# A change to a kernel

A Trainium2 kernel in Tile. Each change is traced through the code before it is run; then its result is given, and at the end why.

## The inputs

From the reference program:

~~~python
D_MODEL = 1024
BATCH = 1
SEQ = 2048
DEPTH = 1
DEC_BATCH = 1
DEC_SEQ = 256
PAST_LEN = 128
MIX_WIDTH = D_MODEL
MLA_HEADS = 8
QK_NOPE_DIM = 64
QK_ROPE_DIM = 32
V_HEAD_DIM = 64
Q_LORA_RANK = 256
KV_LORA_RANK = 128
KV_A_DIM = KV_LORA_RANK + QK_ROPE_DIM
QK_HEAD_DIM = QK_NOPE_DIM + QK_ROPE_DIM
MLA_WIDTH = MLA_HEADS * V_HEAD_DIM
ROPE_THETA = 10000.0
Q_BLOCK = 128
SSD_HEADS = 8
SSD_HEAD_DIM = 64
SSD_WIDTH = SSD_HEADS * SSD_HEAD_DIM
SSD_GROUPS = 2
HEADS_PER_GROUP = SSD_HEADS // SSD_GROUPS
D_STATE = 128
D_CONV = 5
CHUNK = 128
CONV_DIM = SSD_WIDTH + 2 * SSD_GROUPS * D_STATE
D_IN_PROJ = Q_LORA_RANK + KV_A_DIM + SSD_WIDTH + CONV_DIM + 2 * SSD_HEADS
IN_SPLITS = [Q_LORA_RANK,
             Q_LORA_RANK + KV_A_DIM,
             Q_LORA_RANK + KV_A_DIM + SSD_WIDTH,
             Q_LORA_RANK + KV_A_DIM + SSD_WIDTH + CONV_DIM]
D_FF = -(-8 * D_MODEL // (3 * 256)) * 256
EPS = 1e-6
kernel_name = 'hymba_mla_ssd_bidir_encoder'
~~~

The reference program's inputs, by name, type and shape:

~~~text
x_prompt: float32 [1, 2048, 1024]
x_sample: float32 [1, 256, 1024]
attn_norm_g: float32 [1, 1024]
w_in: float32 [1, 1024, 1968]
q_a_norm_g: float32 [1, 256]
w_q_b: float32 [1, 256, 768]
kv_a_norm_g: float32 [1, 128]
w_kv_b: float32 [1, 128, 1024]
conv_w: float32 [1, 5, 1024]
conv_b: float32 [1, 1024]
dt_bias: float32 [1, 2, 8]
a_log: float32 [1, 2, 8]
d_skip: float32 [1, 8]
ssd_norm_g: float32 [1, 512]
attn_out_norm_g: float32 [1, 512]
w_out: float32 [1, 1024, 1024]
ffn_norm_g: float32 [1, 1024]
w_gate: float32 [1, 1024, 2816]
w_up: float32 [1, 1024, 2816]
w_down: float32 [1, 2816, 1024]
final_norm_g: float32 [1024]
~~~

## The kernel

This version passes the check below. Parts that the changes do not touch are left out, as marked.

~~~python
import math
from collections import deque
from contextlib import ExitStack
import numpy as np
import concourse.bass as bass
import concourse.tile as tile
from concourse import mybir
from concourse._compat import with_exitstack
F32 = mybir.dt.float32
F32R = mybir.dt.float32r
I32 = mybir.dt.int32
AF = mybir.ActivationFunctionType
# ... lines 13 to 15 left out
DRAM = bass.MemoryType.DRAM
P = 128
D = 1024
KD = D // P
NH = 8
NOPE, ROPE, VD = 64, 32, 64
QKD = NOPE + ROPE
QL, KVL = 256, 128
SH, SP, NG, NST = 8, 64, 2, 128
SW = SH * SP
# ... lines 26 to 28 left out
NF = FF // P
# ... lines 30 to 35 left out
def hymba_kernel(ctx: ExitStack, tc: tile.TileContext, io, seqs, dbg=None):
    nc = tc.nc
    T = sum(x.shape[0] for x, _ in seqs)
    NT = T // P
    tile_src, tile_dst, tile_pos, seq_tiles = [], [], [], []
    for x, y in seqs:
        first = len(tile_src)
        n = x.shape[0] // P
        seq_tiles.append((first, n))
        for i in range(n):
            tile_src.append(x[i * P:(i + 1) * P, :])
            tile_dst.append(y[i * P:(i + 1) * P, :])
            tile_pos.append(i)
    def blocks(size):
        out = []
        for first, n in seq_tiles:
            for i in range(0, n, size):
                out.append((first + i, min(size, n - i)))
# ... lines 54 to 56 left out
    base = ctx.enter_context(tc.tile_pool(name="base", bufs=1))
    mixer = ExitStack()
    const = mixer.enter_context(tc.tile_pool(name="const", bufs=1))
    dram = ctx.enter_context(tc.tile_pool(name="dram", bufs=1, space=DRAM))
    later = []
    def cload(name, shape, src, pool=const, now=False):
        t = pool.tile(shape, F32, name=name)
        later.append(lambda: nc.sync.dma_start(t, src))
        if now:
            later.pop()()
        return t
    ident = cload("ident", [P, P], io["c_mats"][:, 0, :], base, True)
    g_attn = cload("g_attn", [P, KD], io["attn_norm_g"], now=True)
    cm = cload("cm", [P, 5, P], io["c_mats"][:, 1:, :])
    m_le, m_gt, m_ge, m_lt, m_one = (cm[:, i, :] for i in range(5))
    g_ffn = cload("g_ffn", [P, KD], io["ffn_norm_g"], base)
    g_q = cload("g_q", [P, 2], io["q_a_norm_g"])
    g_kv = cload("g_kv", [P, 1], io["kv_a_norm_g"])
    cw = cload("cw", [P, KD, NTAP], io["conv_w"])
    cb = cload("cb", [P, KD], io["conv_b"])
    rows = cload("rows", [P, 40], io["c_rows"].to_broadcast([P, 40]))
    dtb, alog, dskip = rows[:, 0:16], rows[:, 16:32], rows[:, 32:40]
    dtall = const.tile([P, NT, 16], F32, name="dtall")
# ... lines 80 to 86 stand in the diff
    d_off = dram.tile([4, 2 * NT, SH, P], F32, name="d_off")
    d_x2 = [dram.tile([P, D], F32, name=f"d_x2{i}") for i in range(NT)]
    def f(t):
        return t.bitcast(F32)
    def pool(stack, name, bufs, **kw):
        return stack.enter_context(tc.tile_pool(name=name, bufs=bufs, reuse_waits="tile", **kw))
    def mm3(ps, wh, wl, xh, xl, start, stop):
        nc.tensor.matmul(ps, wh, xh, start=start, stop=False)
        nc.tensor.matmul(ps, wh, xl, start=False, stop=False)
        nc.tensor.matmul(ps, wl, xh, start=False, stop=stop)
    def split_w(hi, lo, raw, eng="pool"):
        if eng == "pool":
            nc.gpsimd.tensor_scalar(hi, raw, 1.0, 0.0, op0=ALU.mult, op1=ALU.add)
        elif eng == "act":
            nc.scalar.activation(hi, raw, AF.Copy)
        else:
            nc.vector.tensor_copy(hi, raw)
        nc.vector.tensor_tensor(lo, raw, f(hi), op=ALU.subtract)
    def split_ps(hi, lo, ps, g=None):
        if g is None:
            nc.scalar.activation(hi, ps, AF.Copy)
            nc.vector.tensor_tensor(lo, ps, f(hi), op=ALU.subtract)
        else:
            nc.scalar.activation(hi, ps, AF.Copy, scale=g)
            nc.vector.scalar_tensor_tensor(lo, ps, g, f(hi), op0=ALU.mult, op1=ALU.subtract)
    def rsqrt(pool, ss, n, width, name):
        ms = pool.tile([P, n], F32, name="rs_ms", tag="rs_ms")
        y = pool.tile([P, n], F32, name="rs_y", tag="rs_y")
        u = pool.tile([P, n], F32, name="rs_u", tag="rs_u")
        nc.vector.tensor_scalar(ms, ss, 1.0 / width, EPS, op0=ALU.mult, op1=ALU.add)
        nc.vector.tensor_scalar(y.bitcast(I32), ms.bitcast(I32), -0.5, MAGIC, op0=ALU.mult, op1=ALU.add)
        for _ in range(3):
            nc.vector.scalar_tensor_tensor(u, y, -0.5, y, op0=ALU.mult, op1=ALU.mult)
            nc.vector.tensor_tensor(u, u, ms, op=ALU.mult)
            nc.vector.scalar_tensor_tensor(y, u, 1.5, y, op0=ALU.add, op1=ALU.mult)
        return y
    banks = pool(ctx, "banks", 1, space=PSUM)
    cycles = {"m": ["ma", "mb"], "t": ["ta", "ta", "tb"]}
    def bank(tag):
        if tag in cycles:
            cycles[tag].append(cycles[tag].pop(0))
            tag = cycles[tag][-1]
        return banks.tile([P, 512], F32, name=f"bank_{tag}", tag=tag, bufs={"ma": 2, "mb": 2, "ta": 2, "tb": 1, "o": 1}[tag])
    hpool = ExitStack()
    hp = pool(hpool, "h", 2, side="right")
    with ExitStack() as ph:
# ... lines 133 to 135 left out
        sb = pool(ph, "a_sb", 2)
# ... lines 137 to 141 left out
        def load_w(dst_hi, dst_lo, src, n):
            raw = sb.tile([P, 2, 512], F32, name="raw", tag="kq", bufs=5)
# ... lines 144 to 146 left out
        def x_rows(t0, nt, room=None):
            ss = sb.tile([P, nt], F32, name="ss", tag="ss")
# ... lines 149 to 168 left out
        def rope(src, nh, pos, name):
# ... lines 170 to 176 left out
            nc.gpsimd.tensor_tensor(a, v, cosb, op=ALU.mult)
            nc.gpsimd.tensor_tensor(b, v, sinb, op=ALU.mult)
            nc.gpsimd.tensor_tensor(v[:, :, 0, :], a[:, :, 0, :], b[:, :, 1, :], op=ALU.subtract)
            nc.gpsimd.tensor_tensor(v[:, :, 1, :], a[:, :, 1, :], b[:, :, 0, :], op=ALU.add)
        def latent(t0, i, hT, ssl):
            hT, c = hT[i // 2], slice(i % 2 * P, (i % 2 + 1) * P)
            ps = bank("m")
            for k in range(KD):
                mm3(ps[:, :WA], hT[:, 0, k, c], hT[:, 1, k, c], wa[:, 0, k, :], wa[:, 1, k, :], k == 0, k == KD - 1)
            lat = sb.tile([P, WA], F32, name="lat", tag="lat", bufs=4)
            nc.scalar.activation(lat, ps[:, :WA], AF.Copy)
            junk2 = sb.tile([P, QL], F32, name="junk2", tag="junk2", bufs=1)
            nc.scalar.activation(junk2, lat[:, :QL], AF.Square, accum_out=ssl[:, 0, i:i + 1])
            nc.scalar.activation(junk2[:, :KVL], lat[:, QL:QL + KVL], AF.Square, accum_out=ssl[:, 1, i:i + 1])
            nc.vector.tensor_copy(dtall[:, t0 + i, :], lat[:, QL + KVL + ROPE:])
            rope(lat[:, QL + KVL:QL + KVL + ROPE].rearrange("p (h r) -> p h r", h=1), 1, tile_pos[t0 + i], "k")
            return lat
        def gate(t0, i, hT):
            hT, c = hT[i // 2], slice(i % 2 * P, (i % 2 + 1) * P)
            ps = bank("m")
            for k in range(KD):
                mm3(ps, hT[:, 0, k, c], hT[:, 1, k, c], wz[:, 0, k, :], wz[:, 1, k, :], k == 0, k == KD - 1)
            z = sb.tile([P, SW], F32, name="z", tag="z")
            nc.scalar.activation(z, ps, AF.Silu)
            nc.sync.dma_start(d_z[t0 + i], z)
        def latent_turn(t0, nt, lats, ssl):
            n = nt * P
            rq = rsqrt(sb, ssl[:, 0, :], nt, QL, "q")
            rk = rsqrt(sb, ssl[:, 1, :], nt, KVL, "k")
            for i in range(nt):
                nc.vector.tensor_scalar(lats[i][:, :QL], lats[i][:, :QL], rq[:, i:i + 1], None, op0=ALU.mult)
                nc.vector.tensor_scalar(lats[i][:, QL:QL + KVL], lats[i][:, QL:QL + KVL], rk[:, i:i + 1], None, op0=ALU.mult)
            lT = sb.tile([P, 2, 3, 512], F32R, name="lT", tag="lT", bufs=1)
            for j in (2, 0, 1):
                ps = bank("t")
                for i in range(nt):
                    nc.tensor.transpose(ps[:, i * P:(i + 1) * P], lats[i][:, j * P:(j + 1) * P], ident)
                split_ps(lT[:, 0, j, :n], lT[:, 1, j, :n], ps[:, :n], g_q[:, j:j + 1] if j < 2 else g_kv[:, 0:1])
            ps = bank("t")
            for i in range(nt):
# ... lines 217 to 223 stand in the diff
            ps = bank("m")
            c = slice(p * P, (p + 1) * P)
            mm3(ps[:, :n], wk[:, 0, 0, c], wk[:, 1, 0, c], lT[:, 0, 2, :n], lT[:, 1, 2, :n], True, True)
            ks = sb.tile([P, 2, 512], F32R, name="kq", tag="kq", bufs=5)
            split_ps(ks[:, 0, :n], ks[:, 1, :n], ps[:, :n])
            nc.sync.dma_start(d_k[p][:, :, t0 * P:t0 * P + n], f(ks)[:, :, :n])
        def vals(t0, i, lT):
            c = slice(i * P, (i + 1) * P)
            ps = bank("m")
            mm3(ps, lT[:, 0, 2, c], lT[:, 1, 2, c], wk[:, 0, 1, :], wk[:, 1, 1, :], True, True)
# ... lines 234 to 237 left out
        def queries(t0, i, lT, qs):
            c = slice(i * P, (i + 1) * P)
            q = sb.tile([P, NH, QKD], F32, name="q", tag="q", bufs=4)
            for j in range(2):
                ps = bank("m")
                s = slice(j * 384, (j + 1) * 384)
                for k in range(2):
                    mm3(ps[:, :384], lT[:, 0, k, c], lT[:, 1, k, c], wq[:, 0, k, s], wq[:, 1, k, s], k == 0, k == 1)
                nc.scalar.activation(q[:, j * 4:(j + 1) * 4, :], ps[:, :384].rearrange("p (h d) -> p h d", h=4), AF.Copy, scale=SCALE)
            rope(q[:, :, NOPE:], NH, tile_pos[t0 + i], "q")
            qs[i] = q
        def query_turn(t0, nt, qs, h):
            n = nt * P
            ps = bank("t")
            for i in range(nt):
                nc.tensor.transpose(ps[:QKD, i * P:(i + 1) * P], qs[i][:, h, :], ident)
            qst = sb.tile([P, 2, 512], F32R, name="kq", tag="kq", bufs=5)[:QKD]
            split_ps(qst[:, 0, :n], qst[:, 1, :n], ps[:QKD, :n])
            nc.sync.dma_start(d_q[h][:, :, t0 * P:t0 * P + n], f(qst)[:, :, :n])
        def load_pair(w, src, n, k):
            load_w(w[:, 0, k:k + 2, :], w[:, 1, k:k + 2, :], src[:, k:k + 2, :], n)
        def load_rest():
            for k in range(0, KD, 2):
                load_pair(wz, io["w_z"], SW, k)
            load_w(wk[:, 0], wk[:, 1], io["w_kv"], 512)
            for j in range(2):
                s = slice(j * 384, (j + 1) * 384)
                load_w(wq[:, 0, :, s], wq[:, 1, :, s], io["w_q"][:, :, s], 384)
        bl = blocks(4)[::-1]
        with tc.manual_schedule(engines={mybir.EngineType.DVE}):
            room = sb.tile([P, 3, D], F32, name="room", tag="lT", bufs=1) if bl[0][1] < 4 else None
            xs, hT = x_rows(*bl[0], room), new_hT(bl[0][1])
            for k in range(0, KD, 2):
                load_pair(wa, io["w_a"], WA, k)
                x_turn(xs, bl[0][1], hT, k)
                x_turn(xs, bl[0][1], hT, k + 1)
        load_rest()
        for job in later:
            job()
        todo = deque()
        for b, (t0, nt) in enumerate(bl):
# ... lines 279 to 284 stand in the diff
            for i in range(nt):
                lats.append(latent(t0, i, hT, ssl))
                for _ in range(4 if i else 0):
                    if todo:
                        todo.popleft()()
            while todo:
                todo.popleft()()
            if nxt:
                for j, t in enumerate(hT):
                    nc.sync.dma_start(d_hT[t0 + 2 * j], f(t))
                xs = x_rows(*nxt)
            gates = deque(lambda i=i: gate(t0, i, hT) for i in range(nt))
            for i in range(nt // 2 if b else nt):
                gates.popleft()()
            lT = latent_turn(t0, nt, lats, ssl)
            qs = {}
            work = [lambda i=i: queries(t0, i, lT, qs) for i in range(nt)]
            work += [lambda p=p: keys(t0, nt, lT, p) for p in range(NH // 2)]
            work += [lambda i=i: vals(t0, i, lT) for i in range(nt)]
            if nxt:
                while gates:
                    gates.popleft()()
                hT = new_hT(nxt[1])
                turns = [lambda k=k: x_turn(xs, nxt[1], hT, k) for k in range(KD)]
            else:
                turns = []
                work[nt + 2:nt + 2] = gates
            for i, job in enumerate(work):
                job()
                if i < len(turns):
                    turns[i]()
            for job in turns[len(work):]:
                job()
            todo.extend(lambda h=h, t0=t0, nt=nt, qs=qs: query_turn(t0, nt, qs, h) for h in range(NH))
        while todo:
            todo.popleft()()
    dpool = pool(mixer, "decays", 1)
    dfs, dtd, dec, dts, coarse, fine, off = (dpool.tile([P, 2, NT, SH], F32, name=m) for m in ("dfs", "dtd", "dec", "dts", "coarse", "fine", "off"))
    dsplit = dpool.tile([P, 2, NT, SH], F32, name="dsplit")
    av = dpool.tile([P, 16], F32, name="av")
    with ExitStack() as ph:
        st = pool(ph, "b_st", 2)
        wps = [pool(ph, f"b_w{i}", 1) for i in range(3)]
        wx = [wps[(j + 4) // 5].tile([P, 2, KD, P], F32R, name=f"wx{j}") for j in range(KD)]
        def soften():
# ... lines 330 to 332 left out
            nc.vector.tensor_scalar(av, av, -1.0, None, op0=ALU.mult)
            u, e, s, s2, w = (t.rearrange("p d c h -> p (d c h)").rearrange("p (c h) -> p c h", h=16) for t in (dfs, dtd, dec, coarse, fine))
            nc.vector.tensor_tensor(u, dtall, bc(dtb), op=ALU.add)
            nc.vector.tensor_scalar(e, u, -1.0, None, op0=ALU.mult)
            nc.vector.tensor_tensor(e, e, u, op=ALU.min)
            nc.scalar.activation(e, e, AF.Exp)
            nc.vector.tensor_scalar(s, e, 2.0, None, op0=ALU.add)
            nc.vector.reciprocal(s, s)
            nc.vector.tensor_tensor(s, s, e, op=ALU.mult)
            nc.vector.tensor_tensor(s2, s, s, op=ALU.mult)
            nc.vector.tensor_scalar(w, s2, 2.0 / 17, None, op0=ALU.mult)
            for c in (15, 13, 11, 9, 7, 5, 3):
                nc.vector.scalar_tensor_tensor(w, w, 2.0 / c, s2, op0=ALU.add, op1=ALU.mult)
            nc.vector.scalar_tensor_tensor(w, w, 2.0, s, op0=ALU.add, op1=ALU.mult)
            nc.vector.scalar_tensor_tensor(u, u, 0.0, w, op0=ALU.max, op1=ALU.add)
            da = e
            nc.vector.tensor_tensor(da, u, bc(av), op=ALU.mult)
            for d in range(2):
                nc.vector.tensor_copy(dts[:, d], u[:, :, d * SH:(d + 1) * SH])
                nc.vector.tensor_copy(dsplit[:, d], da[:, :, d * SH:(d + 1) * SH])
            nc.vector.tensor_scalar(coarse, dsplit, GRID, None, op0=ALU.add)
            nc.vector.tensor_scalar(coarse, coarse, -GRID, None, op0=ALU.add)
            nc.vector.tensor_tensor(fine, dsplit, coarse, op=ALU.subtract)
# ... lines 356 to 361 stand in the diff
        bl = blocks(BT)
        n = BT * P
        starts = {a for a, _ in seq_tiles}
        X, Y, H = {}, {}, {}
        def load_h(b):
            t0, nt = bl[b]
            H[b] = hp.tile([P, 2, KD, n], F32R, name="hT", tag="hT")
            nc.sync.dma_start(f(H[b]), d_hT[t0])
        H.update(enumerate(hT))
        for j in range(KD):
            raw = st.tile([P, KD, P], F32, name="rawx", tag="rawx")
            nc.sync.dma_start(raw, io["w_x"][:, j])
            c = slice(j * P, (j + 1) * P)
# ... lines 375 to 381 stand in the diff
                for k in range(KD):
                    mm3(ps[:, jj, :], wx[j + jj][:, 0, k, :], wx[j + jj][:, 1, k, :], H[b][:, 0, k, :], H[b][:, 1, k, :], k == 0, k == KD - 1)
            nc.scalar.activation(X[b][:, j:j + 2, 2:n + 2], ps, AF.Copy)
        def last(b):
            return b + 1 == len(bl) or bl[b + 1][0] in starts
        def halo(b, j):
            c = slice(j, j + 2)
            if bl[b][0] in starts:
                nc.gpsimd.memset(X[b][:, c, 0:2], 0.0)
            else:
                nc.scalar.activation(X[b][:, c, 0:2], X[b - 1][:, c, n:n + 2], AF.Copy)
                nc.scalar.activation(X[b - 1][:, c, n + 2:n + 4], X[b][:, c, 2:4], AF.Copy)
            if last(b):
                nc.gpsimd.memset(X[b][:, c, n + 2:n + 4], 0.0)
        def conv(b, j):
            t0, nt = bl[b]
            if j == 0:
                Y[b] = sb.tile([P, KD, n], F32, name="Y", tag="Y")
            x, y = X[b], Y[b]
            for j in (j, j + 1):
                nc.scalar.activation(y[:, j, :], x[:, j, 0:n], AF.Identity, bias=cb[:, j:j + 1], scale=cw[:, j, 0:1])
                for t in range(1, NTAP):
                    nc.vector.scalar_tensor_tensor(y[:, j, :], x[:, j, t:t + n], cw[:, j, t:t + 1], y[:, j, :], op0=ALU.mult, op1=ALU.add)
            if j == KD - 1:
# ... lines 406 to 415 left out
        for d, m in enumerate((m_gt, m_lt)):
            nc.vector.tensor_scalar(never[:, d], m, -2.0 ** 100, None, op0=ALU.mult)
        for d in range(2):
            r = mp.tile([P, SH, P], F32R, name=f"rows{d}")
            o = mp.tile([P, P], F32R, name=f"offs{d}")
            raw = sb.tile([P, SH + 1, P], F32, name="rk", tag="Y")
# ... lines 422 to 425 left out
        def load_rows(c):
            for d in range(2):
                r, o = fix[d]
                for q in range(3):
                    at = (0, 8, 32)[q]
                    nc.sync.dma_start(f(r)[at:at + SH], d_cum[q, d * NT + c, :SH * SH * P].rearrange("(h x l) -> h x l", h=SH, l=P))
                for q in range(4):
                    at = (16, 24, 40, 48)[q]
# ... lines 434 to 490 left out
        def scan(c, y, w, xs, bt, yo, xd):
# ... lines 492 to 496 left out
            old = state["s"]
            if old is not None:
                po = bank("tb")
# ... lines 500 to 502 left out
                to = mp.tile([P, SH, SP], F32, name="to", tag="to")
                nc.vector.tensor_tensor(to, po.rearrange("p (h d) -> p h d", h=SH), hb(dfs, 0, c), op=ALU.mult)
                nc.gpsimd.tensor_tensor(yo, yo, to, op=ALU.add)
            for d in range(2):
                po = bank("tb")
# ... lines 508 to 510 left out
                ns = sb.tile([P, SW], F32, name=f"ns{d}", tag=f"ns{d}")
# ... lines 512 to 541 left out
        for b in range(nb + 2):
            parts = {}
            if 0 <= b - 2 < nb:
                t0, nt = bl[b - 2]
                ys = [Y[b - 2][:, :, i * P:(i + 1) * P] for i in range(nt)]
            else:
                nt, ys = 0, []
# ... lines 549 to 574 left out
    mla = {}
    for t0, nt in blocks(4):
        t = mpool.tile([P, nt, SW], F32, name=f"mla{t0}")
        mla.update({t0 + i: t[:, i:i + 1, :] for i in range(nt)})
        mla[t0, nt] = t
    HF = NF // 2
    d_B = {m: dram.tile([P, HF, 512], F32, name=f"d_B{m}") for m in (4, 5, 6, 7)}
    def block_sums():
        for j in range(HF):
            top, low = (op.tile([P, D], F32, name="o", tag="o") for _ in range(2))
            nc.sync.dma_start(top, io["w_down"][j])
            nc.sync.dma_start(low, io["w_down"][j + HF])
            yield
            b11, b12, b21, b22 = top[:, :512], top[:, 512:], low[:, :512], low[:, 512:]
            for m, out, x, y in ((5, b11, b12, b11), (7, b12, b22, b12), (6, b22, b22, b11), (4, b21, b21, b22)):
                nc.gpsimd.tensor_tensor(out, x, y, op=ALU.subtract)
                yield
                nc.sync.dma_start(d_B[m][:, j], out)
    G = 3
    W = G * P
    assert NT % (2 * G) == 0
    order = [c for c, _ in falling(1)]
    parts = [(order[i:i + G], order[i + G:i + 2 * G]) for i in range(0, NT, 2 * G)]
    kv0 = pool(mixer, "c_kv0", 1)
    small = pool(mixer, "d_s", 2)
    w0p = pool(mixer, "d_w0", 1)
    ends = {a + m - 1 for a, m in seq_tiles}
    bst, wo, mix = {}, {}, {}
    def load_wo(k, home):
        wo[k] = home.tile([P, 2, D], F32R, name=f"wo{k}")
        raw = op.tile([P, D], F32, name="o", tag="o")
        nc.sync.dma_start(raw, io["w_out"][:, k, :])
        split_w(wo[k][:, 0], wo[k][:, 1], raw, "pool" if k % 2 else "act")
    def mix_tiles():
        a = kv0.tile([P, 9, SW], F32, name="mixk", tag="k")
        b = kv0.tile([P, NT * P], F32, name="mixv", tag="v")
        mix["y"], mix["z"], mix["sc"] = ([a[:, i, :] for i in r] for r in ((0, 1, 2), (3, 4), (5, 6)))
        mix["g"] = a[:, 7], a[:, 8]
        mix["nsb"], mix["to"] = ([b[:, i * SW:(i + 1) * SW] for i in r] for r in ((0, 1), (2,)))
        mix["ct"] = [b[:, 3 * SW + i * NG * P:3 * SW + (i + 1) * NG * P] for i in range(2)]
        nc.sync.dma_start(mix["g"][0], io["mix_g"][:, :SW].to_broadcast([P, SW]))
        nc.sync.dma_start(mix["g"][1], io["mix_g"][:, SW:].to_broadcast([P, SW]))
    def nxt(name):
        mix[name].append(mix[name].pop(0))
        return mix[name][-1]
    def hbd(a, c):
# ... lines 621 to 666 stand in the diff
                held.append(turn.popleft()())
                if not hold:
                    release()
            while len(prod) > LAG or (prod and not more):
                prod.popleft()()
                if not more:
# ... lines 673 to 685 stand in the diff
            nc.sync.dma_start(f(v), d_v[:, h, :].rearrange("(t p) d -> p t d", p=P))
            return k, v
        def block(h, k, v, t0, nt, s0, sn):
            n = nt * P
# ... lines 690 to 704 stand in the diff
                mm3(ps[:, :m * P], q[:, 0, c], q[:, 1, c], k[:, 0, kk], k[:, 1, kk], True, True)
                nc.vector.tensor_reduce(mx[:, j:j + 1], ps[:, :m * P], axis=AX.X, op=ALU.max, negate=nch == 1)
                return ps
# ... lines 708 to 720 stand in the diff
                    if j == min(1, nch - 1):
                        release()
                        while tail:
                            tail.popleft()()
                    if 2 <= j < nch - 1 or j == 2 == nch - 1:
                        step()
                if nch == 1:
                    step()
                    weight(i, 0, pss[0], mx[:, 0:1])
                    step()
                    continue
                nc.vector.tensor_reduce(mx[:, nch:nch + 1], mx[:, :nch], axis=AX.X, op=ALU.max, negate=True)
                bias = mx[:, nch:nch + 1]
                for j in range(nch - 1):
                    if j < 2:
                        step()
                    weight(i, j, pss[j], bias)
                tail.append(lambda i=i, ps=pss[-1], bias=bias: weight(i, nch - 1, ps, bias))
                step(hold=True)
            po = [None]
            def turned(kt):
# ... lines 742 to 747 stand in the diff
            def product(kt, pT):
                if kt == 0:
                    po[0] = bank("o")
                nc.tensor.matmul(po[0][:, :n], v[:, s0 + kt, :], pT[:, 0, :n], start=kt == 0, stop=False)
                nc.tensor.matmul(po[0][:, :n], v[:, s0 + kt, :], pT[:, 1, :n], start=False, stop=kt == sn - 1)
                if kt == sn - 1:
                    finish()
            def finish():
                ot = lp.tile([P, 512], F32, name="ot", tag="ot")
                nc.scalar.activation(ot[:, :n], po[0][:, :n], AF.Copy)
                late.append((count[0] + 2, lambda: turned_back(ot)))
            def turned_back(ot):
                ri = sb.tile([P, 4, 1], F32, name="ri", tag="ri")
                if nch > 1:
                    nc.vector.tensor_reduce(ri[:, :nt], rs[:, :nt], axis=AX.X, op=ALU.add)
                    nc.vector.reciprocal(ri[:, :nt], ri[:, :nt])
                else:
                    nc.vector.reciprocal(ri[:, :nt], rs[:, :nt])
                ps = bank("t").rearrange("p (i t d) -> p i t d", i=4, t=2)
                for i in range(nt):
                    nc.tensor.transpose(ps[:, i], ot[:, i * P:(i + 1) * P], ident)
                lo = sb.tile([P, 4, VD], F32, name="lo", tag="lo", bufs=1)
                nc.scalar.activation(lo[:, :nt], ps[:, :nt, 1, :], AF.Copy)
                nc.vector.tensor_tensor(lo[:, :nt], ps[:, :nt, 0, :], lo[:, :nt], op=ALU.add)
                nc.gpsimd.tensor_tensor(mla[t0, nt][:, :, h * VD:(h + 1) * VD], lo[:, :nt], ri[:, :nt].to_broadcast([P, nt, VD]), op=ALU.mult)
            for kt in range(sn):
                turn.append(lambda kt=kt: turned(kt))
        work = [(h, s0 + o, min(4, sn - o), s0, sn) for h in range(NH) for s0, sn in seq_tiles for o in list(range(0, sn, 4))[::-1 if h == NH - 1 else 1]]
        heads = {}
        def next_block():
            h, *rest = work.pop(0)
            if h not in heads:
                heads[h] = load_head(h)
            block(h, *heads[h], *rest)
# ... lines 782 to 803 stand in the diff
                step()
    hbs = [pool(ctx, "e_hb0", 1, side="right")]
    H, first_xs = {}, {}
    def columns_of(s, half, xs):
        h = hbs[half].tile([P, KD, W], F32, name=f"hB{half}", tag="hB")
        for k in range(KD):
            ps = bank(("tb", "o")[k % 2])
            for i in range(G):
                nc.tensor.transpose(ps[:, i * P:(i + 1) * P], xs[i][:, k * P:(k + 1) * P], ident)
            nc.scalar.activation(h[:, k, :], ps[:, :W], AF.Copy, scale=g_ffn[:, k:k + 1])
# ... lines 814 to 820 stand in the diff
            for part, src in enumerate((mla[c][:, 0, :], y)):
                ps = bank("t").rearrange("p (k n) -> p k n", k=4)
                for k in range(4):
                    nc.tensor.transpose(ps[:, k, :], src[:, k * P:(k + 1) * P], ident)
                split_ps(mT[:, 0, part * 4:part * 4 + 4, :], mT[:, 1, part * 4:part * 4 + 4, :], ps)
            return mT
        def project(c, mT):
            xt = mp.tile([P, D], F32, name="xr", tag="xr")
            nc.sync.dma_start(xt, tile_src[c])
            for half in range(2):
                s = slice(half * 512, (half + 1) * 512)
                ps = bank("m")
                for k in range(KD):
                    mm3(ps, mT[:, 0, k, :], mT[:, 1, k, :], wo[k][:, 0, s], wo[k][:, 1, s], k == 0, k == KD - 1)
                nc.vector.tensor_tensor(xt[:, s], ps, xt[:, s], op=ALU.add)
            nc.sync.dma_start(d_x2[c], xt)
            if c in order[:2 * G]:
                xn = op.tile([P, D], F32, name="o", tag="o")
                ss = sb.tile([P, 1], F32, name="ss5", tag="ss5")
                nc.scalar.activation(xn, xt, AF.Square, accum_out=ss)
                r = rsqrt(sb, ss, 1, D, "g")
                nc.vector.tensor_scalar(xn, xt, r, None, op0=ALU.mult)
                first_xs[c] = xn
            if c == order[G]:
# ... lines 845 to 851 stand in the diff
            if 0 <= i - 2 < NT:
                mTs[i - 2] = turned(order[i - 2], ys.pop(i - 2))
            if 0 <= i - 3 < NT:
                project(order[i - 3], mTs.pop(i - 3))
    mixer.close()
    HK = KD // 2
    hbs.append(pool(ctx, "e_hb1", 1, side="right"))
    MS = (1, 2, 6, 5, 3, 7, 4)
    d_A = {(m, s): dram.tile([P, HF, G, P], F32, name=f"d_A{m}_{s}") for m in MS for s in range(len(parts))}
    with ExitStack() as ph:
        rp = pool(ph, "e_raw", 3)
        u1 = pool(ph, "e_u1", 1)
        wp = pool(ph, "e_w", 8)
        up = pool(ph, "e_u", 1)
        tp = pool(ph, "e_t", 2)
        gp = pool(ph, "e_g", 1)
        sb = pool(ph, "e_sb", 2)
        def normed(tiles):
            xs = []
            for c in tiles:
                if c in first_xs:
                    xs.append(first_xs.pop(c))
                    continue
                xt = op.tile([P, D], F32, name="o", tag="o")
                nc.sync.dma_start(xt, d_x2[c])
                ss = sb.tile([P, 3], F32, name="ss3", tag="ss3")
                for half in range(2):
                    junk = tp.tile([P, 512], F32, name="junk4", tag="S1")
                    nc.scalar.activation(junk, xt[:, half * 512:(half + 1) * 512], AF.Square, accum_out=ss[:, half:half + 1])
                nc.vector.tensor_tensor(ss[:, 2:3], ss[:, 0:1], ss[:, 1:2], op=ALU.add)
                r = rsqrt(sb, ss[:, 2:3], 1, D, "f")
                nc.vector.tensor_scalar(xt, xt, r[:, 0:1], None, op0=ALU.mult)
                xs.append(xt)
# ... lines 885 to 887 left out
        def split(dst, src):
            nc.scalar.activation(dst[:, 0], src, AF.Copy)
            nc.vector.tensor_tensor(dst[:, 1], src, f(dst)[:, 0], op=ALU.subtract)
# ... lines 891 to 915 left out
        def weights(s, j, m, u):
            if m == 1:
                raw = rp.tile([P, 2, KD, P], F32, name="rawf", tag="rawf")
                nc.sync.dma_start(raw, io["w_gu"][u, :, j::HF])
                raws[u] = raw, None
            raw, s1 = raws[u]
# ... lines 922 to 950 left out
        X, Z, V, C = {}, {}, {}, {}
        def new(name, bufs=1):
            return gp.tile([P, W], F32, name=name, tag=name, bufs=bufs)
        def taken(name, u, ps):
# ... lines 955 to 1013 left out
        for i, (s, j, m, u) in enumerate(groups):
# ... lines 1015 to 1017 left out
            if s + 1 < len(parts) and u:
                if m == 1 and j in (4, 7):
                    turned(s + 1, (j - 4) // 3)
                if j == HF - 1 and m in (1, 2, 5, 3, 7, 4):
# ... lines 1022 to 1024 left out
    with ExitStack() as ph:
        rp = pool(ph, "f_raw", 4)
        ap = pool(ph, "f_a", 2)
        pool(ph, "f_pad", 1).tile([P, 16], F32, name="pad")
        wp = pool(ph, "f_w", 16)
        cp = pool(ph, "f_c", 1)
        gp = pool(ph, "f_g", 1)
        sb = pool(ph, "f_sb", 2)
        gf = gp.tile([P, D], F32, name="gf")
        nc.sync.dma_start(gf, io["final_norm_g"].to_broadcast([P, D]))
        acc = {}
        B = {1: (0, 0), 2: (1, 0), 3: (1, 1)}
        def columns(m, j):
            raw = rp.tile([P, 512], F32, name="rawd", tag="rawd")
            if m in B:
                i, half = B[m]
                nc.sync.dma_start(raw, io["w_down"][j + i * HF, :, half * 512:(half + 1) * 512])
            else:
                nc.sync.dma_start(raw, d_B[m][:, j])
            w = wp.tile([P, 2, 512], F32R, name="wd", tag="wd")
            nc.scalar.activation(w[:, 0], raw, AF.Copy)
            nc.vector.tensor_tensor(w[:, 1], raw, f(w)[:, 0], op=ALU.subtract)
            return w
        n_a = [0]
        def operand(m, s, t):
# ... lines 1050 to 1059 stand in the diff
            nc.scalar.activation(junk, y, AF.Square, accum_out=sst)
            r = rsqrt(sb, sst, 1, D, "o")
            nc.vector.scalar_tensor_tensor(y, y, r, gf, op0=ALU.mult, op1=ALU.mult)
            nc.sync.dma_start(tile_dst[c], y)
        def add(out, ps, x):
            nc.vector.tensor_tensor(out, ps, x, op=ALU.add)
        L, R = slice(0, 512), slice(512, 1024)
        AHEAD = 5
        work = [(m, s, t) for m in (1, 6, 5, 7, 3, 4, 2) for s in range(len(parts)) for t in range(G)]
        n_m = len(parts) * G
        cols = {m: [] for m, _, _ in work}
        def prepare(m, upto):
# ... lines 1072 to 1089 stand in the diff
            y0, y1 = acc[lo[t]], acc[hi[t]]
            if m == 1:
                nc.scalar.activation(y0[:, L], ps, AF.Copy)
            elif m == 6:
                add(y1[:, L], ps, y0[:, L])
            elif m == 5:
                add(y0[:, R], ps, y1[:, L])
            elif m == 7:
                add(y1[:, R], ps, y0[:, R])
                add(y1[:, L], ps, y1[:, L])
            elif m == 3:
                add(y0[:, R], ps, y0[:, R])
                for c in (hi[t], lo[t]):
                    xt = op.tile([P, D], F32, name="o", tag="o")
                    nc.sync.dma_start(xt, d_x2[c])
                    nc.vector.tensor_tensor(acc[c], acc[c], xt, op=ALU.add)
            elif m == 4:
                add(y1[:, L], ps, y1[:, L])
                finish(hi[t], y1)
            else:
                add(y0[:, L], ps, y0[:, L])
                finish(lo[t], y0)
def layout(inputs):
# ... lines 1113 to 1119 left out
    cuts = np.cumsum([0, QL, KVL + ROPE, SW, CONVD, 2 * SH])
    out["w_a"] = kp(np.concatenate([w[:, :cuts[2]], w[:, cuts[4]:]], axis=1))
    out["w_z"] = kp(w[:, cuts[2]:cuts[3]])
    out["w_x"] = kp(w[:, cuts[3]:cuts[4]]).reshape(P, KD, KD, P).transpose(0, 2, 1, 3)
# ... lines 1124 to 1126 left out
    out["w_out"] = kp(a["w_out"][0])
    gu = np.stack([a["w_gate"][0], a["w_up"][0]])
    out["w_gu"] = gu.reshape(2, KD, P, NF, P).transpose(0, 2, 3, 1, 4)
    out["w_down"] = a["w_down"][0].reshape(NF, P, D)
    def cols(g):
# ... lines 1132 to 1148 left out
    for q, at in enumerate((16, 24, 40, 48)):
# ... lines 1150 to 1168 left out
~~~

## The check

Each version is built for the chip and then run in the instruction-level simulator with its race detector on. The run must end, and the outputs must be finite and agree with the reference within bounds. A version can fail by a data race, a semaphore race, a deadlock, NaN or inf, wrong values, a read of memory that it has not written, or a refusal by the build. The simulator fills memory that was never written with NaN and refuses most reads of bytes that still belong to an earlier tile. Tile gives a tile its slot at its first write; tiles of one tag take their slots in the order in which the code first writes them, while other ready work may be reordered; a deadlock over slots is found when the kernel is built.

## Change 1, to the kernel above

~~~diff
--- before.py
+++ after.py
@@ -80,7 +80,7 @@
     d_hT = {t0: dram.tile([P, 2, KD, nt * P], F32, name=f"d_hT{t0}") for t0, nt in blocks(2)}
     d_q = [dram.tile([QKD, 2, T], F32, name=f"d_q{h}") for h in range(NH)]
     d_k = [dram.tile([P, 2, T], F32, name=f"d_k{p}") for p in range(NH // 2)]
-    d_kr = dram.tile([ROPE, 2, T], F32, name="d_kr")
+    d_kr = dram.tile([2 * ROPE, 2, T], F32, name="d_kr")
     d_v = dram.tile([T, NH, P], F32, name="d_v")
     d_z, d_y, d_C, d_sb = ([dram.tile([P, SW if m != "C" else NG * P], F32, name=f"d_{m}{i}") for i in range(NT)] for m in ("z", "y", "C", "sb"))
     d_cum = dram.tile([3, 2 * NT, SH * (SH + 1) * P], F32, name="d_cum")
@@ -217,7 +217,7 @@
                 nc.tensor.transpose(ps[:ROPE, i * P:(i + 1) * P], lats[i][:, QL + KVL:QL + KVL + ROPE], ident)
             krs = sb.tile([P, 2, 512], F32R, name="kq", tag="kq", bufs=5)[:ROPE]
             split_ps(krs[:, 0, :n], krs[:, 1, :n], ps[:ROPE, :n])
-            nc.sync.dma_start(d_kr[:, :, t0 * P:t0 * P + n], f(krs)[:, :, :n])
+            nc.sync.dma_start(d_kr[:ROPE, :, t0 * P:t0 * P + n], f(krs)[:, :, :n])
             return lT
         def keys(t0, nt, lT, p):
             n = nt * P
@@ -279,6 +279,7 @@
             n = nt * P
             if b == 2:
                 nc.sync.dma_start(d_cum.rearrange("q g x -> (q g) x"), io["c_zero"])
+                nc.sync.dma_start(d_kr[ROPE:].rearrange("r t n -> r (t n)"), io["c_zero"][:ROPE, :2 * T])
             nxt = bl[b + 1] if b + 1 < len(bl) else None
             ssl = sb.tile([P, 2, nt], F32, name="ssl", tag="ssl")
             lats = []
@@ -356,6 +357,7 @@
             nc.vector.tensor_scalar(off, dts, 1e-37, None, op0=ALU.max)
             nc.scalar.activation(off, off, AF.Ln)
         soften()
+        xp = pool(ph, "b_x", 3)
         mp = pool(ph, "b_m", 1)
         sb = pool(ph, "b_sb", 2)
         BT = 2
@@ -375,7 +377,7 @@
             split_w(wx[j][:, 0], wx[j][:, 1], raw, "pool" if j % 2 else "act")
         def proj(b, j):
             if j == 0:
-                X[b] = sb.tile([P, KD, n + 4], F32, name="X", tag="X", bufs=3)
+                X[b] = xp.tile([P, KD, n + 4], F32, name="X", tag="X")
             ps = bank("ma").rearrange("p (j n) -> p j n", j=2)
             for jj in range(2):
                 c = slice((j + jj) * P, (j + jj + 1) * P)
@@ -621,46 +623,72 @@
         return a[:, 1, c, :].rearrange("p (h o) -> p h o", o=1).to_broadcast([P, SH, SP])
     def by_head(a):
         return a.rearrange("p (h d) -> p h d", h=SH)
-    def ssd_out(c):
+    def ssd_loads(c):
         y, z, sc = nxt("y"), nxt("z"), nxt("sc")
         nc.sync.dma_start(y, d_y[c])
         nc.sync.dma_start(z, d_z[c])
         nc.sync.dma_start(sc, d_sb[c])
+        ct = None
         if c not in ends:
             ct = nxt("ct")
             nc.sync.dma_start(ct, d_C[c])
-            old = bst["s"]
-            ns = nxt("nsb")
-            nc.gpsimd.tensor_tensor(by_head(ns), by_head(old), hbd(dec, c), op=ALU.mult)
-            nc.vector.tensor_tensor(ns, ns, sc, op=ALU.add)
-            bst["s"] = ns
-            po = bank("t")
+        return y, z, sc, ct
+    def ssd_steps(c, y, z, sc, ct, done):
+        hold = {}
+        def scanned():
+            hold["old"], hold["ns"] = bst["s"], nxt("nsb")
+            nc.gpsimd.tensor_tensor(by_head(hold["ns"]), by_head(hold["old"]), hbd(dec, c), op=ALU.mult)
+            hold["po"] = bank("t")
             for g in range(NG):
                 s = slice(g * 256, (g + 1) * 256)
-                nc.tensor.matmul(po[:, s], ct[:, g * P:(g + 1) * P], old[:, s], start=True, stop=True)
-            to = nxt("to")
-            nc.vector.tensor_tensor(by_head(to), by_head(po), hbd(dfs, c), op=ALU.mult)
-            nc.gpsimd.tensor_tensor(y, y, to, op=ALU.add)
-        else:
-            bst["s"] = sc
-        nc.vector.tensor_tensor(y, y, z, op=ALU.mult)
-        ss = small.tile([P, 16], F32, name="ss2", tag="ss2")
-        nc.scalar.activation(z, y, AF.Square, accum_out=ss[:, 1:2])
-        return y, z, ss
+                nc.tensor.matmul(hold["po"][:, s], ct[:, g * P:(g + 1) * P], hold["old"][:, s], start=True, stop=True)
+            hold["to"] = nxt("to")
+            nc.vector.tensor_tensor(by_head(hold["to"]), by_head(hold["po"]), hbd(dfs, c), op=ALU.mult)
+        def added():
+            nc.vector.tensor_tensor(hold["ns"], hold["ns"], sc, op=ALU.add)
+            bst["s"] = hold["ns"]
+        def summed():
+            nc.gpsimd.tensor_tensor(y, y, hold["to"], op=ALU.add)
+        def gated():
+            if c in ends:
+                bst["s"] = sc
+            nc.vector.tensor_tensor(y, y, z, op=ALU.mult)
+        def squared():
+            ss = small.tile([P, 16], F32, name="ss2", tag="ss2", bufs=3)
+            nc.scalar.activation(z, y, AF.Square, accum_out=ss[:, 1:2])
+            done(y, z, ss)
+        return ([] if c in ends else [scanned, added, summed]) + [gated, squared]
+    def ssd_out(c):
+        out = []
+        for job in ssd_steps(c, *ssd_loads(c), lambda *a: out.extend(a)):
+            job()
+        return out
+    def gather_steps(c, y, z, ss):
+        hold = {}
+        def squared():
+            nc.scalar.activation(z, mla[c][:, 0, :], AF.Square, accum_out=ss[:, 0:1])
+        def rooted():
+            hold["r"] = rsqrt(small, ss[:, :2], 2, SW, "m")
+        def mixed():
+            nc.vector.scalar_tensor_tensor(mla[c][:, 0, :], mla[c][:, 0, :], hold["r"][:, 0:1], mix["g"][0], op0=ALU.mult, op1=ALU.mult)
+        def scaled():
+            nc.vector.scalar_tensor_tensor(y, y, hold["r"][:, 1:2], mix["g"][1], op0=ALU.mult, op1=ALU.mult)
+        return [squared, rooted, mixed, scaled]
     def gather(c, y, z, ss):
-        nc.scalar.activation(z, mla[c][:, 0, :], AF.Square, accum_out=ss[:, 0:1])
-        r = rsqrt(small, ss[:, :2], 2, SW, "m")
-        nc.vector.scalar_tensor_tensor(mla[c][:, 0, :], mla[c][:, 0, :], r[:, 0:1], mix["g"][0], op0=ALU.mult, op1=ALU.mult)
-        nc.vector.scalar_tensor_tensor(y, y, r[:, 1:2], mix["g"][1], op0=ALU.mult, op1=ALU.mult)
+        for job in gather_steps(c, y, z, ss):
+            job()
         return y
     with ExitStack() as ph:
         kvs = [kv0]
         qp = pool(ph, "c_q", 2)
+        pr0, pr1 = pool(ph, "c_p0", 1), pool(ph, "c_p1", 1)
+        free = deque((pr0 if i < 12 else pr1, f"pr{i}") for i in range(20))
         lp = pool(ph, "c_l", 2)
         sb = pool(ph, "c_sb", 2)
         kvs.append(pool(ph, "c_kv1", 1))
         turn, prod, late, held, tail, count = deque(), deque(), deque(), deque(), deque(), [0]
         LAG = 4
+        jobs = deque()
         def step(hold=False):
             more = bool(turn)
             if turn:
@@ -673,13 +701,15 @@
                     break
             if late and late[0][0] <= count[0]:
                 late.popleft()[1]()
+            if jobs and count[0] % 2:
+                jobs.popleft()()
             count[0] += 1
         def release():
             while held:
                 held.popleft()()
         def load_head(h):
             kv = kvs[h % 2]
-            k = kv.tile([QKD, 2, T], F32R, name="k", tag="k")
+            k = kv.tile([P, 2, T], F32R, name="k", tag="k")
             nc.sync.dma_start(f(k)[:NOPE], d_k[h // 2][(h % 2) * NOPE:(h % 2 + 1) * NOPE])
             nc.sync.dma_start(f(k)[NOPE:], d_kr)
             v = kv.tile([P, NT, P], F32R, name="v", tag="v")
@@ -690,15 +720,16 @@
             first = count[0] == 0
             chunks = [(a, min(4, sn - a)) for a in range(0, sn, 4)]
             nch = len(chunks)
-            q = qp.tile([QKD, 2, 512], F32R, name="q", tag="q")
-            nc.sync.dma_start(f(q)[:, :, :n], d_q[h][:, :, t0 * P:t0 * P + n])
-            rs = sb.tile([P, 4, nch], F32, name="rs", tag="rs", bufs=4)
-            pr = {}
+            q = qp.tile([P, 2, 512], F32R, name="q", tag="q")
+            nc.sync.dma_start(f(q)[:QKD, :, :n], d_q[h][:, :, t0 * P:t0 * P + n])
+            nc.sync.dma_start(f(q)[QKD:, :, :n], d_q[h][:P - QKD, :, t0 * P:t0 * P + n])
+            rs = qp.tile([P, 4, 4], F32, name="rs", tag="rs", bufs=4)[:, :, :nch]
+            pr, taken = {}, {}
             def score(i, j, mx):
                 a, m = chunks[j]
                 c = slice(i * P, (i + 1) * P)
-                if first and i % 2 and j < 3:
-                    ps = bank("t")
+                if first and i < 3:
+                    ps = bank(("ma", "ma", "ta", "ta")[j])
                 else:
                     ps = bank("m")
                 kk = slice((s0 + a) * P, (s0 + a + m) * P)
@@ -708,13 +739,15 @@
             def weight(i, j, ps, bias):
                 m = chunks[j][1]
                 if sn > 2:
-                    e = sb.tile([P, 512], F32, name="pr", tag="pr", bufs=20)
+                    at = free.popleft()
+                    e = at[0].tile([P, 512], F32, name="pr", tag=at[1])
+                    taken.setdefault(j, []).append(at)
                 else:
                     e = sb.tile([P, 256], F32, name="pr1", tag="pr1", bufs=2)
                 nc.scalar.activation(e[:, :m * P], ps[:, :m * P], AF.Exp, bias=bias, accum_out=rs[:, i, j:j + 1])
                 pr[i, j] = e
             for i in range(nt):
-                mx = sb.tile([P, 5], F32, name="mx", tag="mx", bufs=4)
+                mx = qp.tile([P, 16], F32, name="mx", tag="mx", bufs=4)
                 pss = []
                 for j in range(nch):
                     pss.append(score(i, j, mx))
@@ -742,6 +775,8 @@
                 ps = bank("t")
                 for i in range(nt):
                     nc.tensor.transpose(ps[:, i * P:(i + 1) * P], pr[i, kt // 4][:, kt % 4 * P:(kt % 4 + 1) * P], ident)
+                if kt % 4 == 3:
+                    free.extend(taken.pop(kt // 4, ()))
                 pT = lp.tile([P, 2, 512], F32R, name="pT", tag="pT", bufs=6)
                 prod.append(lambda: product(kt, pT))
                 return lambda: split_ps(pT[:, 0, :n], pT[:, 1, :n], ps[:, :n])
@@ -782,22 +817,37 @@
         next_block()
         sums = block_sums()
         with tc.manual_schedule(engines={mybir.EngineType.PE, mybir.EngineType.Activation, mybir.EngineType.DVE, mybir.EngineType.Pool}):
-            ys = {}
+            ys, third = {}, []
             while work:
                 next_block()
                 for _ in range(2):
                     next(sums, None)
-                if len(work) == 3:
+                if len(work) == 4:
                     for _ in sums:
                         pass
                     mix_tiles()
-                    load_wo(0, w0p)
-                if len(work) < 3:
-                    ys[2 - len(work)] = ssd_out(order[2 - len(work)])
-                if len(work) == 1:
-                    ys[0] = gather(order[0], *ys[0])
-            for i in (1, 2):
-                ys[i] = gather(order[i], *ys[i])
+                    wo[0] = w0p.tile([P, 2, D], F32R, name="wo0")
+                    raw = op.tile([P, D], F32, name="o", tag="o")
+                    nc.sync.dma_start(raw, io["w_out"][:, 0, :])
+                    jobs.extend([
+                        lambda: nc.scalar.activation(wo[0][:, 0], raw, AF.Copy),
+                        lambda: nc.vector.tensor_tensor(wo[0][:, 1], raw, f(wo[0])[:, 0], op=ALU.subtract)])
+                    loads = [ssd_loads(c) for c in order[:2]]
+                    for i in range(2):
+                        jobs.extend(ssd_steps(order[i], *loads[i], lambda *a, i=i: ys.update({i: a})))
+                    jobs.append(lambda: third.append(ssd_loads(order[2])))
+                if len(work) == 3:
+                    while jobs:
+                        jobs.popleft()()
+                    jobs.extend(ssd_steps(order[2], *third[0], lambda *a: ys.update({2: a})))
+                if len(work) == 2:
+                    while jobs:
+                        jobs.popleft()()
+                    jobs.extend(job for t in zip(*(gather_steps(order[i], *ys[i]) for i in range(3))) for job in t)
+            while jobs:
+                jobs.popleft()()
+            for i in range(3):
+                ys[i] = ys[i][0]
             while tail:
                 tail.popleft()()
             while turn or prod or late:
@@ -814,7 +864,7 @@
         H[s, half] = h
     with ExitStack() as ph:
         sb = pool(ph, "d_sb", 2)
-        wp = pool(ph, "d_w", 1)
+        wps = [pool(ph, f"d_w{k}", 1) for k in range(1, KD)]
         mp = pool(ph, "d_m", 2)
         def turned(c, y):
             mT = mp.tile([P, 2, KD, P], F32R, name="mT", tag="mT", bufs=3)
@@ -845,7 +895,7 @@
                 columns_of(0, 0, [first_xs.pop(t) for t in order[:G]])
         mTs = {}
         for k in range(1, KD):
-            load_wo(k, wp)
+            load_wo(k, wps[k - 1])
         for i in range(2, NT + 3):
             if 2 < i < NT:
                 ys[i] = gather(order[i], *ssd_out(order[i]))
@@ -1050,10 +1100,19 @@
             raw = ap.tile([P, HF, P], F32, name="rawa", tag="rawa")
             nc.sync.dma_start(raw, d_A[m, s][:, :, t])
             n_a[0] += 1
+            if n_a[0] == 3:
+                out = []
+                for j in range(0, HF, 4):
+                    jn = min(4, HF - j)
+                    a = op.tile([P, 2, 4, P], F32R, name="a3", tag="o")
+                    nc.scalar.activation(a[:, 0, :jn], raw[:, j:j + jn], AF.Copy)
+                    nc.vector.tensor_tensor(a[:, 1, :jn], raw[:, j:j + jn], f(a)[:, 0, :jn], op=ALU.subtract)
+                    out += [(a[:, 0, i, :], a[:, 1, i, :]) for i in range(jn)]
+                return out
             a = hbs[n_a[0] % 2].tile([P, 2, HF, P], F32R, name="as", tag="hB")
             nc.scalar.activation(a[:, 0], raw, AF.Copy)
             nc.vector.tensor_tensor(a[:, 1], raw, f(a)[:, 0], op=ALU.subtract)
-            return a
+            return [(a[:, 0, j, :], a[:, 1, j, :]) for j in range(HF)]
         def finish(c, y):
             junk = gp.tile([P, D], F32, name="junk5", tag="junk5")
             sst = sb.tile([P, 1], F32, name="sst", tag="sst")
@@ -1072,18 +1131,18 @@
             while len(cols[m]) < upto:
                 cols[m].append(columns(m, len(cols[m])))
         prepare(1, AHEAD)
-        ahead = operand(*work[0])
+        ahead = deque(operand(*w) for w in work[:3])
         for i, (m, s, t) in enumerate(work):
             lo, hi = parts[s]
             prepare(m, HF)
-            a = ahead
-            if i + 1 < len(work):
-                ahead = operand(*work[i + 1])
+            a = ahead.popleft()
+            if i + 1 < len(work) and not ahead:
+                ahead.append(operand(*work[i + 1]))
             if i % n_m == n_m - 2 and i + 2 < len(work):
                 prepare(work[i + 2][0], AHEAD)
             ps = bank("m")
             for j in range(HF):
-                mm3(ps, a[:, 0, j, :], a[:, 1, j, :], cols[m][j][:, 0], cols[m][j][:, 1], j == 0, j == HF - 1)
+                mm3(ps, *a[j], cols[m][j][:, 0], cols[m][j][:, 1], j == 0, j == HF - 1)
             if m == 1:
                 for c in (lo[t], hi[t]):
                     acc[c] = cp.tile([P, D], F32, name=f"acc{c}", tag=f"acc{c}")
~~~

### Trace

1. Hunks in order.
 - `d_kr` grows to 64 rows; its first 32 take the old store, and rows 32..63 take `io["c_zero"][:ROPE, :2 * T]` at `b == 2`.
 - `X` moves from `sb` (bufs=3) to its own pool `xp`, also 3.
 - `ssd_out` and `gather` become job lists; `ss2` gets bufs=3.
 - New pools `c_p0`, `c_p1` hold 20 tags `pr0..pr19`, with a `free` deque; `step` runs one of `jobs` on odd counts.
 - `k` and `q` are widened to 128 partitions; `rs` and `mx` move to `qp`.
 - The first block's score banks change to ma, ma, ta, ta for `i < 3`.
 - The last head runs mixing jobs at `len(work)` 4, 3 and 2.
 - `wo` weights get one pool each.
 - The final phase takes three operands ahead, one of them in `op` tag "o"; `mm3` takes pairs.

2. Sizes. The inputs give 2048 and 256 rows, so T = 2304 and NT = 18, which satisfies `assert NT % (2 * G) == 0`. The sequences have 16 and 2 tiles. `blocks(4)` makes five blocks per pass, so `b == 2` occurs. `d_cum` viewed as "(q g) x" is 108 by 9216, and `c_zero` fills it, so a 32 by 4608 slice is in bounds.

3. Do the added partitions of q and k give wrong scores? `f(k)[NOPE:]` is 64 partitions and `d_kr` now has 64 rows. Rows 96..127 of k are zeros in both hi and lo parts. Rows 96..127 of q are `d_q[h][:32]`, finite stored values. Each added product is finite times zero. Score slices stay below n, which both q loads cover. Closed by `d_kr[ROPE:]` being written from zeros before the loads.

4. Can `free.popleft()` find an empty deque? A block with sn = 16, nt = 4 has nch = 4 and takes 16 tags; its last weight waits in `tail`. Each row i makes four steps: one at j = 2, two in the weight loop, one with hold.
 - First block: 20 down to 5, with one weight pending.
 - Second block, i = 0: tail takes 1 (4 left), three weights (1 left), and the fourth turn (kt = 3) returns 4 (5 left).
 - i = 1 repeats: 4, 1, 5. The last row ends at 5.
 - The sn = 2 block makes four steps and uses `pr1`, so after its tail (4 left) it ends at 8. The following 16-tile block ends its first row at 9.
 The deque never empties. The tags return after the `nc.tensor.transpose` calls that read them, so each new tile of a tag is traced after the old one's last reader. Closed.

5. First-block banks: in row 1, j = 0 and j = 1 take the two `ma` slots, whose weights were traced in row 0. The pending row 0, j = 3 weight runs at j == 1, before row 1 takes `ta` again at j = 2 and 3. Closed.

6. Is `mix_tiles` at `len(work) == 4` too early for head 6's tiles in `kv0`? With the 16-tile sequence first, head 6's last block leaves 12 + 2 = 14 turns. Head 7's first block has 16 steps: 14 turns, then two steps with `more` false, one product each. `prod` goes 4, 3, 2, so two products still read head 6's `v` when `mixv` is named. Its first write is a DMA on `nc.sync`, which is not among the manual engines, and it can wait for the slot.
 The two products run at steps 3 and 4 of the next block. The first job reading `ct` (`scanned` for `order[1]`) comes fifth at the earliest, near step 9 or 10. PE therefore reaches the products without needing `mixv`. No cycle is shown here.

7. The jobs of `ssd_steps`. `scanned` reads `bst["s"]`, which `gated` of the end tile or `added` of the preceding tile sets earlier in the list. `third` is loaded by the last job of the first batch; the drain at `len(work) == 3` guarantees `third[0]`. Three `ss2` tiles live at once and bufs=3 holds them. `y` and `sc` have three views, and `z` has two; `z` is reused for `order[2]` after its earlier use as a square's output. GpSimd's operands here are SBUF only; the PSUM `po` is read by `nc.vector`. Closed for these.

8. The jobs of `gather_steps`, added at `len(work) == 2`:
 `jobs.extend(job for t in zip(*(gather_steps(order[i], *ys[i]) for i in range(3))) for job in t)`.
 Each list is `[squared, rooted, mixed, scaled]`. The zip yields squared0, squared1, squared2, rooted0, rooted1, rooted2, mixed0, mixed1, mixed2, scaled0, scaled1, scaled2. All `ys` are present, because the drain just before runs every pending `squared`.

9. Which tiles are live across `rooted`? It stores `hold["r"] = rsqrt(small, ss[:, :2], 2, SW, "m")`. `rsqrt` allocates `rs_ms`, `rs_y` and `rs_u` with no `bufs` argument and returns `y`, the `rs_y` tile. `small = pool(mixer, "d_s", 2)`, so tag `rs_y` has two slots. The bufs=3 was given to `ss2` alone.
 - rooted0 writes rs_y number 0: slot 0.
 - rooted1 writes rs_y number 1: slot 1.
 - rooted2 needs a slot for rs_y number 2. Number 0 is still to be read by mixed0 (`hold["r"][:, 0:1]`) and scaled0 (`hold["r"][:, 1:2]`). Number 1 is likewise held by mixed1 and scaled1.
 Earlier the same `gather` ran root, mix and scale for one tile before the next, so one `rs_y` was live at a time and two slots sufficed.

10. Can other ordering save it? rooted2's first write of rs_y is `nc.vector.tensor_scalar(y.bitcast(I32), ...)`. mixed0 and scaled0 are `nc.vector.scalar_tensor_tensor`. All of these lie inside `tc.manual_schedule` with `EngineType.DVE` listed, so the Vector instructions keep the code's order: rooted2 stands before mixed0. The write waits for slot 0 or 1, each slot's release waits for a later instruction on the same in-order engine, and that instruction waits behind the write. The cycle holds whether the jobs run one per odd step or in `while jobs`, because both pop the same deque in the same order. `rs_ms` and `rs_u` are last used inside their own call, so they do not add to it.

11. Remaining places. The per-k `wo` pools each hold one tile, as the single-pool names did. In the final phase `n_a[0] == 3` yields three "o" tiles (HF = 11 gives 4, 4, 3), each 4 KiB per partition, equal to the [P, D] tiles of that tag. `bufs` of `op` is in a left-out line, so that demand is left open. The deque of operands refills only when empty, so positions match `work`.

12. Weighing. The q/k padding, the `free` count, the bank choice and the `kv0` reuse close. The `rs_y` demand of three live tiles over two slots, with the Vector order fixed by hand, is certain on every schedule and does not depend on data. Slot deadlocks are found while the kernel is built, ahead of any simulated fault. The forecast is a deadlock at rooted2.

Verdict before the run: it deadlocks (chance of passing: 4 in 100).

### Result

The version deadlocked.

~~~text
DeadlockException: Deadlock detected!
Tile o_17692 (needed by I-17693, InstDMACopy from kernel.py::608) is waiting for a slot of tag 'o' (without tag= or offset=, a tile's tag is its name) of pool 'e_o' (bufs=4); all of that tag's slots are held by o_17672, o_17677, o_17682, o_17687.
Tile rs_y_17296 (needed by I-17299, InstTensorScalarPtr from kernel.py::117) is waiting for a slot of tag 'rs_y' (without tag= or offset=, a tile's tag is its name) of pool 'd_s' (bufs=2); all of that tag's slots are held by rs_y_17198, rs_y_17258.
Tile bank_tb_17358 (needed by I-17359, InstMatmult from kernel.py::777) is waiting for a slot of tag 'tb' of pool 'banks' (bufs=1); all of that tag's slots are held by bank_tb_17287.
If the tiles on a line above must be live at the same time, raise bufs= for their tag or give some of them another tag.
  line 1225, in kernel: nc = build(arrays)
  line 1219, in build: with tile.TileContext(nc, schedule_with_timeline_sim=True) as tc:
~~~

## Trying a fix

Step 9 found this fault, and step 10 its Vector order. The message's `rs_y_17296` is rooted2's tile; `rs_y_17198` and `rs_y_17258`, of rooted0 and rooted1, hold both `d_s` slots. The waits on `o` and `tb` follow the stuck Vector queue. Each tile's mixing and scaling must precede the next root.

~~~diff
--- before.py
+++ after.py
@@ -844,5 +844,7 @@
                     while jobs:
                         jobs.popleft()()
-                    jobs.extend(job for t in zip(*(gather_steps(order[i], *ys[i]) for i in range(3))) for job in t)
+                    mixes = [gather_steps(order[i], *ys[i]) for i in range(3)]
+                    jobs.extend(s[0] for s in mixes)
+                    jobs.extend(job for s in mixes for job in s[1:])
             while jobs:
                 jobs.popleft()()
~~~

The squares still come first, and then each tile is rooted, mixed and scaled in turn. One `rs_y` is live at a time, so two slots suffice, and the list keeps its twelve jobs. No space is added; the three `ss2` tiles fit their three slots. The remaining risk is a fault that this deadlock hid: the reuse of `kv0`, or the third operand in tag `o`, whose four slots the message confirms. Chance of passing: 83 in 100.

The patched version passed the check.

The run confirms that the `rs_y` deadlock is gone and that no fault lay hidden behind it for this check; the patched version was not run on a chip. The patch cures the fault for the check. It gives up the three-way interleaving of roots, mixing and scaling, while the squares stay in front and the jobs stay spread over the steps. The statement above that each tile's mixing and scaling must precede the next root is stricter than two slots demand. Two roots may stand before any mixing, as long as the first tile is mixed and scaled before the third root.

## Why change 1 failed

Where a fixed engine order puts the last reads of earlier tiles of a tag behind the first write of a later one, the tag needs a slot for each of those tiles and one for the later tile. The rule comes from the `bufs` of `small` and the engine list of `tc.manual_schedule`; the message confirms it. Before the change, `gather` rooted, mixed and scaled one tile before the next, which protected the same lines.

On a chip. The build stops while the instructions are being ordered, so no program exists and nothing reaches a chip.

The trace in hindsight. Step 7's view count is false for `sc`: `mix_tiles` gives it two views, `(5, 6)`, and only `y` has three. The forecast does not rest on it, and the patched version passes with the same two views. Steps 9 and 10 decided the case and hold.

Step 10 leaned on the meaning of `tc.manual_schedule`, taken from its name and engine list; the message bears it out. Step 11 left open the `bufs` of `op`, a left-out line; the message prints 4 for tag "o" of pool `e_o`. That pool is `op`: line 608, which the message names, is the load of `raw` in `load_wo`, a tile that `op` makes under tag "o". Steps 6 and 7 leaned on orders that left-out lines set. The patched version's pass shows that the padding, `free`, bank and `kv0` changes of steps 3 to 6 do not fail this check when run together; none was run alone. The trace forecast no second fault, and none showed.

To carry over. When per-tile job lists are interleaved under a fixed engine order, count how many results of each helper, such as the tile `rsqrt` returns, stay live before their last reader, and compare that with the `bufs` of the helper's own tag, not only of the tags the change raised.
